# MoE pre-norm gain moved from token-major rows to the dispatched expert input, with engine reassignment and load reordering

A Trainium2 kernel in raw Bass, reviewed for correctness before it was run.

## The reference

~~~python
import jax, jax.numpy as jnp
from jax import lax
import numpy as np
D_MODEL = 1024
BATCH = 1
SEQ = 256
DEPTH = 1
DEC_BATCH = 8
DEC_SEQ = 4
PAST_LEN = 2048
PAGE_SIZE = 128
RW_HEADS = 8
RW_HEAD_DIM = 64
RW_WIDTH = RW_HEADS * RW_HEAD_DIM
DECAY_LORA = 64
ICLR_LORA = 64
GATE_LORA = 128
RW_PROJ = 3 * RW_WIDTH + DECAY_LORA + ICLR_LORA + GATE_LORA
GN_EPS = 64e-5
CONV_WIDTH = D_MODEL - RW_WIDTH
CONV_GROUPS = 8
CONV_K = 31
LN_EPS = 1e-5
MIX_WIDTH = RW_WIDTH + CONV_WIDTH
IN_PROJ = RW_PROJ + 2 * CONV_WIDTH
N_MEM = 256
X_HEADS = 4
X_HEAD_DIM = D_MODEL // X_HEADS
ATTN_SCALE = X_HEAD_DIM ** -0.5
N_EXPERTS = 32
TOP_K = 4
D_EXPERT = D_MODEL
SWIGLU_LIMIT = 7.0
SWIGLU_ALPHA = 1.702
NORM_EPS = 1e-5
kernel_name = "hybrid_rwkv7_conformer_memxattn_moe_step"
def rms_norm(x, g):
    xf = x.astype(jnp.float32)
    y = xf * lax.rsqrt(jnp.mean(xf * xf, axis=-1, keepdims=True) + NORM_EPS)
    return (y * g.astype(jnp.float32)).astype(x.dtype)
def _wkv7_step(S, inp):
    r_t, d_t, k_t, v_t, a_t, b_t = inp
    sa = jnp.einsum('bhij,bhj->bhi', S, a_t)
    S = S * d_t[:, :, None, :] + sa[..., None] * b_t[:, :, None, :] + v_t[..., None] * k_t[:, :, None, :]
    y = jnp.einsum('bhij,bhj->bhi', S, r_t)
    return S, y
def rwkv7_group(p, prev, s0, mu, w0, w_dup, a0, a_up, g_up, k_k, k_a, r_k, gn_g, gn_b):
    B, T, _ = p.shape
    H, N = RW_HEADS, RW_HEAD_DIM
    f32 = jnp.float32
    ps = jnp.concatenate([prev[:, None, :], p[:, :-1, :]], axis=1)
    z = p + mu * (ps - p)
    c1, c2, c3 = RW_WIDTH, 2 * RW_WIDTH, 3 * RW_WIDTH
    c4 = c3 + DECAY_LORA
    c5 = c4 + ICLR_LORA
    r, k, v = z[..., :c1], z[..., c1:c2], z[..., c2:c3]
    wd, ad, gd = z[..., c3:c4], z[..., c4:c5], z[..., c5:]
    w = -jax.nn.softplus(-(w0 + jnp.tanh(wd) @ w_dup)) - 0.5
    a = jax.nn.sigmoid(a0 + ad @ a_up)
    g = jax.nn.sigmoid(gd) @ g_up
    heads = lambda t: t.reshape(B, T, H, N).astype(f32)
    r, w, k, v, a = heads(r), heads(w), heads(k), heads(v), heads(a)
    kk = k * k_k.reshape(H, N).astype(f32)
    kk = kk / jnp.maximum(jnp.sqrt(jnp.sum(kk * kk, axis=-1, keepdims=True)), 1e-12)
    k = k * (1.0 + (a - 1.0) * k_a.reshape(H, N).astype(f32))
    decay = jnp.exp(-jnp.exp(w))
    xs = tuple(jnp.moveaxis(t, 1, 0) for t in (r, decay, k, v, -kk, kk * a))
    s_fin, y = lax.scan(_wkv7_step, s0.astype(f32), xs)
    y = jnp.moveaxis(y, 0, 1)
    mean = jnp.mean(y, axis=-1, keepdims=True)
    var = jnp.mean(jnp.square(y - mean), axis=-1, keepdims=True)
    yn = (y - mean) * lax.rsqrt(var + GN_EPS) * gn_g.reshape(H, N).astype(f32) + gn_b.reshape(H, N).astype(f32)
    bonus = jnp.sum(r * k * r_k.astype(f32), axis=-1, keepdims=True) * v
    out = ((yn + bonus).reshape(B, T, RW_WIDTH) * g.astype(f32)).astype(p.dtype)
    return out, p[:, -1, :], s_fin.astype(s0.dtype)
def conv_group(p, buf, dw_w, dw_b, ln_g, ln_b):
    u = p[..., :CONV_WIDTH] * jax.nn.sigmoid(p[..., CONV_WIDTH:])
    ext = jnp.concatenate([buf.astype(u.dtype), u], axis=1)
    c = lax.conv_general_dilated(ext, dw_w[:, None, :].astype(u.dtype), window_strides=(1,), padding='VALID',
                                 dimension_numbers=('NWC', 'WIO', 'NWC'),
                                 feature_group_count=CONV_WIDTH) + dw_b
    cf = c.astype(jnp.float32)
    mean = jnp.mean(cf, axis=-1, keepdims=True)
    var = jnp.mean(jnp.square(cf - mean), axis=-1, keepdims=True)
    cn = (cf - mean) * lax.rsqrt(var + LN_EPS) * ln_g.astype(jnp.float32) + ln_b.astype(jnp.float32)
    return jax.nn.silu(cn).astype(p.dtype), ext[:, -(CONV_K - 1):, :]
def memory_kv(mem, g_mem, w_mk, w_mv):
    B = mem.shape[0]
    m = rms_norm(mem, g_mem)
    k = (m @ w_mk).reshape(B, N_MEM, X_HEADS, X_HEAD_DIM)
    v = (m @ w_mv).reshape(B, N_MEM, X_HEADS, X_HEAD_DIM)
    return k, v
def cross_attn(h, mk, mv, w_q, w_o):
    B, T, _ = h.shape
    f32 = jnp.float32
    q = (h @ w_q).reshape(B, T, X_HEADS, X_HEAD_DIM)
    s = jnp.einsum('bthd,bmhd->bhtm', q.astype(f32), mk.astype(f32)) * ATTN_SCALE
    pr = jax.nn.softmax(s, axis=-1)
    o = jnp.einsum('bhtm,bmhd->bthd', pr, mv.astype(f32)).reshape(B, T, D_MODEL).astype(h.dtype)
    return o @ w_o
def moe(h, w_router, b_router, w_gate, b_gate, w_up, b_up, w_down, b_down):
    B, T, D = h.shape
    t = h.reshape(B * T, D)
    logits = (t @ w_router + b_router).astype(jnp.float32)
    top_v, top_i = lax.top_k(logits, TOP_K)
    probs = jax.nn.softmax(top_v, axis=-1)
    comb = jnp.sum(jax.nn.one_hot(top_i, N_EXPERTS, dtype=jnp.float32) * probs[..., None], axis=1)
    y = jnp.zeros((B * T, D), jnp.float32)
    for e in range(N_EXPERTS):
        gate = jnp.minimum(t @ w_gate[e] + b_gate[e], SWIGLU_LIMIT)
        up = jnp.clip(t @ w_up[e] + b_up[e], -SWIGLU_LIMIT, SWIGLU_LIMIT)
        hid = (up + 1.0) * gate * jax.nn.sigmoid(gate * SWIGLU_ALPHA)
        y = y + comb[:, e:e + 1] * (hid @ w_down[e] + b_down[e]).astype(jnp.float32)
    return y.astype(h.dtype).reshape(B, T, D)
def layer(x, mk, mv, prev, s0, buf, lw):
    h = rms_norm(x, lw['g_mix'])
    p = h @ lw['w_in']
    rw, new_prev, new_s = rwkv7_group(p[..., :RW_PROJ], prev, s0, lw['mu_shift'], lw['w0'], lw['w_decay_up'],
                                      lw['a0'], lw['w_iclr_up'], lw['w_glora_up'], lw['k_k'], lw['k_a'],
                                      lw['r_k'], lw['gn_g'], lw['gn_b'])
    cv, new_buf = conv_group(p[..., RW_PROJ:], buf, lw['dw_w'], lw['dw_b'], lw['cln_g'], lw['cln_b'])
    x = x + jnp.concatenate([rw, cv], axis=-1) @ lw['w_out']
    x = x + cross_attn(rms_norm(x, lw['g_xattn']), mk, mv, lw['w_q'], lw['w_o'])
    x = x + moe(rms_norm(x, lw['g_moe']), lw['w_router'], lw['b_router'], lw['w_moe_gate'], lw['b_moe_gate'],
                lw['w_moe_up'], lw['b_moe_up'], lw['w_moe_down'], lw['b_moe_down'])
    return x, new_prev, new_s, new_buf
def setup_inputs(seed: int = 0) -> dict:
    key = jax.random.key(seed)
    ks = iter(jax.random.split(key, 64))
    nrm = lambda shape, s: jax.random.normal(next(ks), shape, jnp.float32) * s
    L, D, E, F = DEPTH, D_MODEL, N_EXPERTS, D_EXPERT
    return {
        'x_prompt': nrm((BATCH, SEQ, D), 1.0),
        'x_sample': nrm((DEC_BATCH, DEC_SEQ, D), 1.0),
        'mem_prompt': nrm((BATCH, N_MEM, D), 1.0),
        'state_shift': nrm((L, DEC_BATCH, RW_PROJ), 1.0),
        'state_wkv': nrm((L, DEC_BATCH, RW_HEADS, RW_HEAD_DIM, RW_HEAD_DIM), 1.0),
        'state_conv': nrm((L, DEC_BATCH, CONV_K - 1, CONV_WIDTH), 0.5),
        'cache_mem_k': nrm((L, DEC_BATCH, N_MEM, X_HEADS, X_HEAD_DIM), 1.0),
        'cache_mem_v': nrm((L, DEC_BATCH, N_MEM, X_HEADS, X_HEAD_DIM), 1.0),
        'g_mix': 1.0 + nrm((L, D), 0.02),
        'w_in': nrm((L, D, IN_PROJ), D ** -0.5),
        'mu_shift': jax.random.uniform(next(ks), (L, RW_PROJ), jnp.float32, 0.0, 1.0),
        'w0': jax.random.uniform(next(ks), (L, RW_WIDTH), jnp.float32, -6.0, -0.5),
        'w_decay_up': nrm((L, DECAY_LORA, RW_WIDTH), 0.1),
        'a0': nrm((L, RW_WIDTH), 0.1),
        'w_iclr_up': nrm((L, ICLR_LORA, RW_WIDTH), 0.5 * ICLR_LORA ** -0.5),
        'w_glora_up': nrm((L, GATE_LORA, RW_WIDTH), GATE_LORA ** -0.5),
        'k_k': 0.85 + nrm((L, RW_WIDTH), 0.02),
        'k_a': 1.0 + nrm((L, RW_WIDTH), 0.02),
        'r_k': nrm((L, RW_HEADS, RW_HEAD_DIM), 0.1),
        'gn_g': 1.0 + nrm((L, RW_WIDTH), 0.02),
        'gn_b': nrm((L, RW_WIDTH), 0.01),
        'dw_w': nrm((L, CONV_K, CONV_WIDTH), CONV_K ** -0.5),
        'dw_b': nrm((L, CONV_WIDTH), 0.01),
        'cln_g': 1.0 + nrm((L, CONV_WIDTH), 0.02),
        'cln_b': nrm((L, CONV_WIDTH), 0.01),
        'w_out': nrm((L, MIX_WIDTH, D), MIX_WIDTH ** -0.5),
        'g_xattn': 1.0 + nrm((L, D), 0.02),
        'g_mem': 1.0 + nrm((L, D), 0.02),
        'w_q': nrm((L, D, D), D ** -0.5),
        'w_mk': nrm((L, D, D), D ** -0.5),
        'w_mv': nrm((L, D, D), D ** -0.5),
        'w_o': nrm((L, D, D), D ** -0.5),
        'g_moe': 1.0 + nrm((L, D), 0.02),
        'w_router': nrm((L, D, E), D ** -0.5),
        'b_router': nrm((L, E), 0.01),
        'w_moe_gate': nrm((L, E, D, F), D ** -0.5),
        'b_moe_gate': nrm((L, E, F), 0.01),
        'w_moe_up': nrm((L, E, D, F), D ** -0.5),
        'b_moe_up': nrm((L, E, F), 0.01),
        'w_moe_down': nrm((L, E, F, D), F ** -0.5),
        'b_moe_down': nrm((L, E, D), 0.01),
        'g_final': 1.0 + nrm((D,), 0.02),
    }
def reference(x_prompt, x_sample, mem_prompt, state_shift, state_wkv, state_conv, cache_mem_k, cache_mem_v,
              g_mix, w_in, mu_shift, w0, w_decay_up, a0, w_iclr_up, w_glora_up, k_k, k_a, r_k, gn_g, gn_b,
              dw_w, dw_b, cln_g, cln_b, w_out, g_xattn, g_mem, w_q, w_mk, w_mv, w_o,
              g_moe, w_router, b_router, w_moe_gate, b_moe_gate, w_moe_up, b_moe_up, w_moe_down, b_moe_down,
              g_final):
    bp = x_prompt.shape[0]
    dt = x_prompt.dtype
    xp, xs = x_prompt, x_sample
    sh_p_l, wkv_p_l, cv_p_l, mk_p_l, mv_p_l = [], [], [], [], []
    sh_s_l, wkv_s_l, cv_s_l = [], [], []
    for l in range(DEPTH):
        lw = dict(g_mix=g_mix[l], w_in=w_in[l], mu_shift=mu_shift[l], w0=w0[l], w_decay_up=w_decay_up[l],
                  a0=a0[l], w_iclr_up=w_iclr_up[l], w_glora_up=w_glora_up[l], k_k=k_k[l], k_a=k_a[l],
                  r_k=r_k[l], gn_g=gn_g[l], gn_b=gn_b[l], dw_w=dw_w[l], dw_b=dw_b[l], cln_g=cln_g[l],
                  cln_b=cln_b[l], w_out=w_out[l], g_xattn=g_xattn[l], w_q=w_q[l], w_o=w_o[l],
                  g_moe=g_moe[l], w_router=w_router[l], b_router=b_router[l], w_moe_gate=w_moe_gate[l],
                  b_moe_gate=b_moe_gate[l], w_moe_up=w_moe_up[l], b_moe_up=b_moe_up[l],
                  w_moe_down=w_moe_down[l], b_moe_down=b_moe_down[l])
        mk_p, mv_p = memory_kv(mem_prompt, g_mem[l], w_mk[l], w_mv[l])
        prev0 = jnp.zeros((bp, RW_PROJ), dt)
        s00 = jnp.zeros((bp, RW_HEADS, RW_HEAD_DIM, RW_HEAD_DIM), dt)
        buf0 = jnp.zeros((bp, CONV_K - 1, CONV_WIDTH), dt)
        xp, sh_p, wkv_p, cv_p = layer(xp, mk_p, mv_p, prev0, s00, buf0, lw)
        xs, sh_s, wkv_s, cv_s = layer(xs, cache_mem_k[l], cache_mem_v[l], state_shift[l], state_wkv[l],
                                      state_conv[l], lw)
        sh_p_l.append(sh_p); wkv_p_l.append(wkv_p); cv_p_l.append(cv_p)
        mk_p_l.append(mk_p); mv_p_l.append(mv_p)
        sh_s_l.append(sh_s); wkv_s_l.append(wkv_s); cv_s_l.append(cv_s)
    y_prompt = rms_norm(xp, g_final)
    y_sample = rms_norm(xs, g_final)
    return (y_prompt, y_sample,
            jnp.stack(sh_p_l), jnp.stack(wkv_p_l), jnp.stack(cv_p_l), jnp.stack(mk_p_l), jnp.stack(mv_p_l),
            jnp.stack(sh_s_l), jnp.stack(wkv_s_l), jnp.stack(cv_s_l))
_drawn_inputs = setup_inputs
def setup_inputs(seed=0):
    import zlib
    import numpy as np
    out = dict(_drawn_inputs(seed))
    spreads = {}
    factors = {'k_k': 8.415,
     'gn_b': 8.0,
     'dw_b': 2.865,
     'g_mem': 3.112,
     'b_moe_gate': 8.0,
     'b_moe_up': 8.0,
     'b_moe_down': 8.0,
     'g_final': 8.241,
     'k_a': 2.718,
     'gn_g': 3.227,
     'cln_b': 3.576}
    for name, (base, spread) in spreads.items():
        noise = np.random.default_rng([zlib.crc32(name.encode()), seed]).standard_normal(out[name].shape)
        drawn = base * np.exp(spread * noise) if base else spread * noise
        out[name] = __import__('jax').numpy.asarray(drawn.astype(out[name].dtype))
    for name, factor in factors.items():
        out[name] = (out[name] * factor).astype(out[name].dtype)
    return out
~~~

## The kernel before

This version passed the check below.

Parts that the change does not touch are left out, as marked.

~~~python
from contextlib import ExitStack
import concourse.bass as bass
from concourse import mybir
F32 = mybir.dt.float32
I32 = mybir.dt.int32
ALU = mybir.AluOpType
ACT = mybir.ActivationFunctionType
AX = mybir.AxisListType
P = 128
D = 1024
KT = D // P
SEQ = 256
NB, NT = 8, 4
TOK = SEQ + NB * NT
TT = 3
NE, TOPK = 32, 4
CAP = 64
ROUNDS = -(-TOK // CAP)
PAIRS = NE // 2
SLOTS = 6
RW = 14
CT = 4
TAPS = 31
PEXT = 1 + SEQ + NB * (1 + NT)
EXT = TAPS - 1 + SEQ + NB * (TAPS - 1 + NT)
CH = 64
NC = 5
TW = NC * CH
MEM = 256
XH = 4
KAPPA = 0.6065306597126334
LEVELS = (2, 4, 8, 16, 32)
W_IN_ORDER = (12, 13, 4, 5, 6, 7, 14, 18, 15, 19, 16, 20, 17, 21, 0, 1, 2, 3, 8, 9, 10, 11)
VEC = dict(g_mix=0, g_mem=8, g_x=16, g_moe=24, mu=32, w0=46, a0=50, k_k=54, k_a=58, r_k=62, gn_g=66, gn_b=70,
           dw_b=74, cln_g=78, cln_b=82, dw_w=86)
VECW = 86 + CT * TAPS
CONST = dict(ident=(0, 128), ones=(128, 128), before=(256, 128), mean64=(384, 128), iota=(512, 64), istack=(576, 64),
             causal=(640, 128), causal_s=(768, 128), levels=(896, 6 * 64), of_sample=(1280, 8), not_sample=(1288, 8),
             valid=(1296, 3))
CONSTW = 1300
FRONT = ([("w_in", n, n % 2) for n in range(6)] + [("w_mk", n, n) for n in range(2)] + [("w_mv", n, n) for n in range(2)]
# ... lines 42 to 44 left out
FIRST_SLOT = 2
FRONT_FILLS = [sum(f[2] == i for f in FRONT) for i in range(SLOTS)]
# ... lines 47 to 50 left out
def build(nc, A, O):
    with ExitStack() as ctx:
        def sb(name, shape, dt=F32):
            return ctx.enter_context(nc.sbuf_tensor(name, shape, dt))
        def sem(name):
            return ctx.enter_context(nc.semaphore(name))
# ... lines 57 to 65 left out
        SLOT = 4 * D
# ... lines 67 to 81 left out
        PC = sb("PC", [P, CT, NC - 1])
# ... lines 83 to 97 left out
        QK = part(arena, 12984, NC, CT, 3 * CH)
        Vtok = part(arena, 16824, NC, CT, CH)
        gate = part(arena, 18104, CT, TW)
        QR = part(arena, 19384, CT, NC, 3 * CH)
        lora_wa = part(arena, 19384, 512)
        lora_g = part(arena, 19384 + 512, 512)
        shift_in = part(arena, 19384 + 1024, RW, NB)
        tlora = part(arena, 19384 + 1152, 2, TW)
        q = part(arena, 19384, KT, TOK)
        xsq = part(arena, 12984, KT, TOK)
        probs = part(arena, 12984, 8, MEM)
        probsT = part(arena, 15032, 2, 8, P)
        osam = part(arena, 17080, MEM)
        ssam = part(arena, 10752, NB, MEM)
        ssamT = part(arena, 2304, 2 * NB, P)
        rs_mem = tmp2[:, 0, 0:MEM]
        x_tok = part(arena, 0, TT, D)
        h_tok = part(arena, 3072, TT, D)
        g_row = arena[:, 6144:7168]
        gf_row = arena[:, 7168:8192]
        xe = part(arena, 8448, KT, 2, CAP)
        gmin = arena[:, 9472:9984]
        sig = arena[:, 9984:10496]
        b_gate = arena[0:NE, 10752:11776]
        b_up = arena[0:NE, 11776:12800]
        b_down = arena[0:NE, 12800:13824]
        ug = arena[:, 14336:14848]
        hid = arena[:, 14848:15360]
        hexT = part(arena, 15360, 4, 2, CAP)
        ye = (arena[:, 15872:16384], arena[:, 13824:14336])
        gT = part(arena, 16384, 2, TT * P)
        pick = part(arena, 17152, TT, 2, CAP)
        wpick = part(arena, 17536, TT, 2, 2, CAP)
        combT = arena[0:NE, 18304:18688]
        one_e = part(arena, 18688, 2, CAP)[0:NE]
        w_r = part(arena, 18816, KT, NE)
        b_r = arena[:, 19072:19104]
        logit = part(arena, 19104, TT, NE)
# ... lines 136 to 143 left out
        need = arena[:, 19844:19847]
        esum = arena[:, 19847:19850]
        ntop = arena[:, 19850:19853]
        ssq = arena[:, 19853:19856]
        sqx = part(arena, 20152, KT, TT * P)
        rstd = ssq
        load = arena[:, 19856:19857]
        load_i = sb("load_i", [P, 1], I32)
        y = x_tok
        before, iota, valid = C("before"), C("iota"), C("valid")
        pext = part(scratch, 0, RW, PEXT)
        z = part(scratch, 4160, RW, TW)
        sw = part(scratch, 8640, CT, TW)
        cum = part(scratch, 9920, CT, TW)
        Pm = part(scratch, 11200, CT, TW)
        Pinv = part(scratch, 12480, CT, TW)
        Pex = part(scratch, 13760, CT, TW)
        rmask = Pex
        iclr = part(scratch, 15040, CT, TW)
        bt = part(scratch, 0, CT, TW)
        kt = part(scratch, 1280, CT, TW)
        QS = part(scratch, 1280, CT, CH)
        S0s = part(scratch, 5120, CT, NB, CH)
        LT = part(scratch, 2560, NC, CT, P)
        X = part(scratch, 5120, NC, CT, P)
        XT = part(scratch, 7680, NC, CT, P)
# ... lines 170 to 176 left out
        WY = part(scratch, 16128, CT, CH)
# ... lines 178 to 185 left out
        ps = ctx.enter_context(nc.psum_tensor("ps", [P, 8, 512], F32))
        psX = ps[:, 0:2, :].rearrange("p b f -> p (b f)")
        psY = ps[:, 2:4, :].rearrange("p b f -> p (b f)")
        psG, psU, psD, psT = (ps[:, b, :] for b in (4, 5, 6, 7))
        psP = [psX, psY]
        INV = NC + (len(LEVELS) - 1) * (NC - 1)
        NAMES = """x_in2 router_in wr_ready xsq down_done sum_ps x_in const_in mem_in lora_in shift_ld ext_ld state_ld sq_done log root kk_max h_done mem_h
            pool_i p_ps p_out z_done convgate u_done tl lora_ps sw_done a_done g_done kk_done scan cumex exps pc_done
            mk_ps mk_out mv_ps mv_out prep mix_b v_ps v_out cm_ps cm_out tok_ps tok_out lt_copied x0t x0_ps x0_out
            m_ready z_ps z_out xz_ps x_add xt_ps xt_out ws_ps ws_out u_ps u_out ys_ps s_out y_out st_ps s0_out
            sf_ps wf um_ready sd_ps snew yc cc cnorm csig mix_done
            conv wout_ps xres q_ps q_out s_ps s_max s_exp s_norm pt_ps pt_out o_ps o_out
            sk_ps ss_max ss_exp ss_norm st2_ps st2_out sv_ps so_out so_ps oT_out wo_ps xres2 osent conv_sent state_sent dve_c
            small_in xt_done xt_out2 ssq_done logit_ps max_done exp_done mask_done pos_ps
            route_ready
            pick_ready disp_done xe_ready one_ready gate_done g_ready sig_ready up_done wpickT_done gT_ready hid_ready hT_done hT_ready
            ye_ready scat_done y_added fin_ssq out_ready out_sent round_pos pool_c dve_m""".split()
        S = {n: sem(n) for n in NAMES}
        slot_in = [sem(f"slot_in{i}") for i in range(SLOTS)]
        slot_free = [sem(f"slot_free{i}") for i in range(SLOTS)]
        block = ctx.enter_context(nc.Block())
        def counted(eng):
            n = {}
# ... lines 209 to 218 left out
                ins.then_inc(self.s, 1)
                self.n += 1
                self.eng.wait_ge(self.s, self.base + self.n)
        @block.sync
        def _(sp):
            sp.dma_start(xT[:, 0:4, :], A["xT"][:, 0:4, :]).then_inc(S["x_in"], 16)
            sp.dma_start(xT[:, 4:, :], A["xT"][:, 4:, :]).then_inc(S["x_in2"], 16)
            sp.dma_start(const[:, :], A["const"]).then_inc(S["const_in"], 16)
            sp.dma_start(vec[:, :], A["vec"]).then_inc(S["const_in"], 16)
            sp.dma_start(memT, A["memT"]).then_inc(S["mem_in"], 16)
            sp.dma_start(shift_in, A["shift"]).then_inc(S["shift_ld"], 16)
            def fill(name, n, *waits):
                i, _ = front_fill(name, n)
                for s, v in waits:
                    sp.wait_ge(S[s], v)
                src = A[name][n]
                dst = part(ring, i * SLOT, src.shape[1])
                sp.dma_start(dst, src).then_inc(slot_in[i], 16)
            fill("w_in", 0)
            fill("w_in", 1)
            sp.dma_start(lora_wa, A["lora_wa"]).then_inc(S["lora_in"], 16)
            sp.dma_start(lora_g, A["lora_g"]).then_inc(S["lora_in"], 16)
            for c in range(CT):
                sp.dma_start(ext[:, c, TAPS - 1 + SEQ:].rearrange("p (b t) -> p b t", b=NB)[:, :, 0:TAPS - 1],
                             A["conv"][:, c, :, :]).then_inc(S["ext_ld"], 16)
            for n in range(2, 6):
                fill("w_in", n, ("p_ps", 4 * (n - 1)))
            fill("w_mk", 0, ("p_ps", 20))
            fill("w_mk", 1, ("p_ps", 22))
# ... lines 248 to 253 left out
            sp.wait_ge(S["mix_done"], 2)
            sp.dma_start(w_r, A["w_router"]).then_inc(S["router_in"], 16)
            sp.dma_start(b_r, A["b_router"].broadcast_to([P, NE])).then_inc(S["router_in"], 16)
            fill("w_q", 0)
            fill("w_q", 1, ("osent", 16 * 3))
# ... lines 259 to 262 left out
            fill("cache_k", 3, ("wout_ps", 8))
            fill("cache_v", 0, ("q_ps", 4))
            fill("cache_v", 1, ("q_ps", 8))
            fill("cache_v", 2, ("sk_ps", 1))
            fill("cache_v", 3, ("sk_ps", 2))
            fill("w_o", 0, ("sk_ps", 3))
            fill("w_o", 1, ("sk_ps", 4))
            sp.wait_ge(S["oT_out"], 1)
            sp.wait_ge(S["o_out"], 1)
            for dst, name in ((g_row, "g_moe_row"), (gf_row, "g_final_row")):
                sp.dma_start(dst, A[name].broadcast_to([P, dst.shape[1]])).then_inc(S["small_in"], 16)
            for dst, name in ((b_gate, "b_gate"), (b_up, "b_up"), (b_down, "b_down")):
                sp.dma_start(dst, A[name]).then_inc(S["small_in"], 16)
            MATRICES = ((A["w_gate"], 0), (A["w_up"], 0), (A["w_gate"], 1), (A["w_up"], 1), (A["w_down"], 0), (A["w_down"], 1))
            last_front = [("wo_ps", 4), ("wo_ps", 8)] + [("sv_ps", n + 1) for n in range(4)]
            def experts(q, s, first):
                for n, (w, p) in enumerate(MATRICES):
                    for c in range(2):
                        i = (FIRST_SLOT + 2 * n + c) % SLOTS
                        if first and n < 3:
# ... lines 283 to 297 left out
            for j in range(TT):
                sp.wait_ge(S["out_ready"], j + 1)
                sp.dma_start(O["y"][:, j, :], h_tok[:, j, :]).then_inc(S["out_sent"], 16)
            sp.wait_ge(S["out_sent"], 16 * TT)
            sp.wait_ge(S["osent"], 16 * 3)
# ... lines 303 to 312 left out
        def _(pool):
# ... lines 314 to 322 left out
            tell("pool_i", g.memset(rmask[:, :, SEQ:TW].rearrange("p c (n t) -> p c n t", t=NT)[:, :, :, 0:1], 0.0), False)
            pool.wait_ge(S["shift_ld"], 16)
            tell("pool_i", g.tensor_copy(pext[:, :, 1 + SEQ:].rearrange("p c (b t) -> p c b t", b=NB)[:, :, :, 0:1],
                                         shift_in.unsqueeze(3)))
            pool.wait_ge(S["p_out"], 2 * RW)
            tell("pool_i", g.tensor_copy(shift_out[:, :, 0:1], pext[:, :, SEQ:SEQ + 1]), False)
            tell("pool_i", g.tensor_copy(shift_out[:, :, 1:].unsqueeze(3),
                                         pext[:, :, 1 + SEQ:].rearrange("p c (b t) -> p c b t", b=NB)[:, :, :, NT:NT + 1]))
            pool.dma_start(O["shift"], shift_out[:, :, :]).then_inc(S["conv_sent"], 16)
            pool.wait_ge(S["exps"], 1)
            tell("pc_done", g.tensor_copy(PC[:, :, :].unsqueeze(3),
# ... lines 334 to 362 left out
        def _(pe):
# ... lines 364 to 453 left out
            H = [slice(0, CH), slice(CH, P)]
# ... lines 455 to 538 left out
            for n in range(NC - 1):
                pe.wait_ge(S["s0_out"], n) if n else pe.wait_ge(S["lt_copied"], 3)
                W, Y = (lambda o, c: ps[o, 0, c * CH:(c + 1) * CH]), (lambda o, c: ps[o, 2, c * P:(c + 1) * P])
# ... lines 542 to 561 left out
            R = [slice(0, NB * NT), slice(CH, CH + NB * NT)]
# ... lines 563 to 596 left out
            for c in (1, 2, 3, 0):
                if c == 0:
                    pe.wait_ge(S["root"], 4)
                last = mm(ps[:, c, 0:TOK], mean64, yT[:, c, 0:TOK])
            last.then_inc(S["sum_ps"], 1)
# ... lines 602 to 606 left out
            for part_, ks in enumerate((range(CT, KT), range(CT))):
                pe.wait_ge(S["mix_done"], part_ + 1)
                for m in range(KT):
                    if m == 4 and not part_:
                        pe.wait_ge(S["root"], 5)
                    i, f = front_fill("w_out", m // 4)
                    pe.wait_ge(slot_in[i], 16 * (f + 1))
# ... lines 614 to 679 left out
            pe.wait_ge(S["router_in"], 32)
            pe.wait_ge(S["wr_ready"], 1)
            def route(k):
                pe.wait_ge(S["xres2"], k + 1)
                for j in range(TT):
                    nc.tensor.matmul(psT[:, j * NE:(j + 1) * NE], xT[:, k, j * P:(j + 1) * P], w_r[:, k, :],
                                     start=(k == 0 and j == 0), stop=(k == KT - 1), skip_group_check=True)
                pe.wait_ge(S["xsq"], k + 1)
                for j in range(TT):
                    last = nc.tensor.matmul(psT[:, TT * NE + j:TT * NE + j + 1], sqx[:, k, j * P:(j + 1) * P], ones[:, 0:1],
                                            start=False, stop=(k == KT - 1), skip_group_check=True)
                return last
            for n in range(2):
                linear("w_o", n, mix, TOK, range(6), "wo_ps", 4 * n, lambda m: ("xres2", m + 1),
                       after=lambda m: route(m - 1) if m else None)
            route(KT - 1).then_inc(S["logit_ps"], 1)
            for j in range(TT):
                if j == 2:
                    pe.wait_ge(S["xt_out2"], 1)
                for k in range(KT):
                    last = nc.tensor.transpose(psP[j % 2][:, k * P:(k + 1) * P], xT[:, k, j * P:(j + 1) * P], ident)
                last.then_inc(S["xt_done"], 1)
            pe.wait_ge(S["mask_done"], 1)
            for j in range(TT):
                for i in range(j + 1):
                    nc.tensor.matmul(psG[:, j * NE:(j + 1) * NE], ones if i < j else before, mask[:, i, :],
                                     start=(i == 0), stop=(i == j))
            for i in range(TT):
                last = nc.tensor.matmul(psG[:, TT * NE:(TT + 1) * NE], ones, mask[:, i, :],
                                        start=(i == 0), stop=(i == TT - 1))
            last.then_inc(S["pos_ps"], 1)
            pe.wait_ge(S["small_in"], 16 * 5)
            pe.wait_ge(S["route_ready"], 1)
            n = pe.value_load(load_i[0:1, 0:1], min_val=0, max_val=TOK)
            def product(ps, lhs, slots, fill, bias, done, swap=False):
                at = [slice(CAP * (h ^ swap), CAP * (h ^ swap) + CAP) for h in range(2)]
                for k in range(KT):
                    i = (FIRST_SLOT + slots + k // 4) % SLOTS
                    if k % 4 == 0:
                        pe.wait_ge(slot_in[i], 16 * (fill + 1 + FRONT_FILLS[i]))
                    for h in range(2):
# ... lines 721 to 728 left out
            def step(r, q, s):
# ... lines 730 to 738 left out
                def scatter():
                    pe.wait_ge(S["ye_ready"], 2 * s + 2)
                    for j in range(TT):
                        if j == 2:
                            pe.wait_ge(S["y_added"], 3 * s + 4)
                        for h in range(2):
                            last = nc.tensor.matmul(psP[(j + 1) % 2][:, h * 512:(h + 1) * 512], gT[:, h, j * P:(j + 1) * P],
                                                    ye[h], start=True, stop=True)
                        last.then_inc(S["scat_done"], 1)
                pe.wait_ge(S["pick_ready"], r * (PAIRS + 1) + q + 1)
                pe.wait_ge(S["y_added"], 3 * s + 2)
                for k in range(KT):
                    for j in range(TT):
                        last = nc.tensor.matmul(psX[:, k * P:(k + 1) * P], h_tok[:, j, k * P:(k + 1) * P],
                                                pick[:, j, :, :], start=(j == 0), stop=(j == TT - 1))
                last.then_inc(S["disp_done"], 1)
                pe.wait_ge(S["y_added"], 3 * s + 3)
                for p in range(2):
                    for j in range(TT):
# ... lines 758 to 760 left out
                pe.wait_ge(S["one_ready"], s + 1)
                pe.wait_ge(S["xe_ready"], s + 1)
                product(psG, in_xe(0), 0, 2 * s, (one_e[:, 0, :], b_gate), "gate_done")
                product(psU, in_xe(0), 2, 2 * s, (one_e[:, 0, :], b_up), "up_done")
# ... lines 765 to 778 left out
        def _(act):
            a = nc.scalar
            tell = counted(act)
            def copy(out, in_, scale=1.0):
                return a.activation(out, in_, ACT.Copy, scale=scale)
            act.wait_ge(S["x_in"], 16)
            a.activation(mix[:, 0:4, :], xT[:, 0:4, 0:TOK], ACT.Square)
            act.wait_ge(S["x_in2"], 16)
            tell("sq_done", a.activation(mix[:, 4:, :], xT[:, 4:, 0:TOK], ACT.Square), False)
            act.wait_ge(S["mem_in"], 16)
            tell("sq_done", a.activation(part(arena, 4352, KT, MEM), memT, ACT.Square), False)
            def inv_root(need, out, in_, scale, eps_at=None):
# ... lines 791 to 899 left out
            act.wait_ge(S["pt_ps"], 1)
            tell("pt_out", copy(probsT.rearrange("p m u a -> p (m u a)"), ps[:, 0:4, :].rearrange("p b f -> p (b f)")), False)
            act.wait_ge(S["ss_max"], 1)
            tell("ss_exp", a.activation(ssam, ssam, ACT.Exp, scale=1.0 / 16, bias=amax[:, 8:9], accum_out=asum[:, 8:9]), False)
            act.wait_ge(S["o_ps"], 1)
            tell("o_out", copy(mix[:, :, 0:SEQ], ps[:, 0:4, :].rearrange("p h (d t) -> p (h d) t", d=2)), False)
            act.wait_ge(S["st2_ps"], 1)
            tell("st2_out", copy(ssamT.rearrange("p j a -> p (j a)"), ps[:, 4:8, :].rearrange("p b f -> p (b f)")), False)
            act.wait_ge(S["sv_ps"], 4)
            tell("so_out", copy(osam, ps[:, 4, 0:MEM]), False)
            act.wait_ge(S["so_ps"], 1)
            for d in range(2):
                last = copy(mix.rearrange("p (h d) t -> p h d t", d=2)[:, :, d, SEQ:TOK],
                            ps[:, 5, d * P:(d + 1) * P].rearrange("p (h t) -> p h t", h=XH))
            tell("oT_out", last, False)
            for m in range(KT):
                act.wait_ge(S["xres2"], m + 1)
                tell("xsq", a.activation(sqx[:, m, :], xT[:, m, :], ACT.Square), False)
            inv_root((S["logit_ps"], 1), rstd, psT[:, TT * NE:TT * NE + TT], 1.0 / D, 0)
            for j in range(TT):
                act.wait_ge(S["xt_done"], j + 1)
                nc.scalar.activation(x_tok[:, j, :], psP[j % 2][:, :], ACT.Copy).then_inc(S["xt_out2"], 1)
            act.wait_ge(S["max_done"], 1)
            for j in range(TT):
                nc.scalar.activation(comb[:, j, 0:NE], logit[:, j, :], ACT.Exp, bias=ntop[:, j:j + 1]).then_inc(S["exp_done"], 1)
            act.wait_ge(S["route_ready"], 1)
            n = act.value_load(load_i[0:1, 0:1], min_val=0, max_val=TOK)
            def step(r, q, s):
                act.wait_ge(S["disp_done"], s + 1)
                nc.scalar.activation(xe[:, :, :, :].rearrange("p k a c -> p (k a c)"), psX, ACT.Copy).then_inc(S["xe_ready"], 1)
                act.wait_ge(S["wpickT_done"], s + 1)
                nc.scalar.activation(gT[:, :, :], psY.rearrange("p (a t) -> p a t", a=2)[:, :, 0:TT * P], ACT.Copy).then_inc(S["gT_ready"], 1)
                for p in range(2):
                    st = 2 * s + p
                    act.wait_ge(S["g_ready"], st + 1)
                    nc.scalar.activation(sig, gmin, ACT.Sigmoid, scale=1.702).then_inc(S["sig_ready"], 1)
                    act.wait_ge(S["hT_done"], st + 1)
                    nc.scalar.activation(hexT.rearrange("p a b c -> p (a b c)"), psT, ACT.Copy).then_inc(S["hT_ready"], 1)
                    act.wait_ge(S["down_done"], st + 1)
                    for h in range(2):
                        o = slice(CAP * (h ^ p), CAP * (h ^ p) + CAP)
                        last = nc.scalar.activation(ye[h][o], psD[o], ACT.Copy)
                    last.then_inc(S["ye_ready"], 1)
            rounds(act, n, step)
            act.wait_ge(S["fin_ssq"], 1)
            for j in range(TT):
                nc.scalar.activation(h_tok[:, j, :], y[:, j, :], ACT.Square,
                                     accum_out=ssq[:, j:j + 1]).then_inc(S["ssq_done"], 1)
            inv_root((S["ssq_done"], 3), ssq, ssq, 1.0 / D, 0)
        @block.vector
        def _(dve):
# ... lines 951 to 958 left out
            MUL, ADD, SUB = ALU.mult, ALU.add, ALU.subtract
# ... lines 960 to 962 left out
            def norm(n, src, out, rs, w, g, done):
                dve.wait_ge(S["root"], n)
                for k in range(KT):
                    tell(done, stt(out[:, k, 0:w], src[:, k, 0:w], V(g, k), rs, MUL, MUL), False)
            norm(1, xT, hT, rs[:, :], TOK, "g_mix", "h_done")
            dve.wait_ge(S["h_done"], KT)
            norm(2, memT, memT, rs_mem, MEM, "g_mem", "mem_h")
            def shift(lo, hi):
                pe3 = pext[:, lo:hi, 1 + SEQ:].rearrange("p c (b t) -> p c b t", b=NB)
                tell("dve_c", tt(z[:, lo:hi, 0:SEQ], pext[:, lo:hi, 0:SEQ], pext[:, lo:hi, 1:1 + SEQ], SUB), False)
# ... lines 973 to 1026 left out
            link(stt(kmod, kmod, 1.0, z[:, 4:8, :], ADD, MUL))
            dve.wait_ge(S["root"], 3)
            link(tt(kk, kk, tmp, MUL))
            dve.wait_ge(S["exps"], 3)
# ... lines 1031 to 1122 left out
            tell("snew", tt(S0f, S0f, ps[:, 4:8, :], ADD), False)
            dve.wait_ge(S["root"], 4)
            link(tt(cv, cv, rsb, MUL))
            for c in range(CT):
# ... lines 1127 to 1133 left out
            S0c = S0s.rearrange("p c b i -> p (c b) i")
            tell("snew", tt(S0c, S0c, PCs[:, :, :].rearrange("p c b -> p (c b)").unsqueeze(2).broadcast_to([P, CT * NB, CH]), MUL), False)
            dve.wait_ge(S["root"], 5)
            link(tt(y0, y0, t2[:, :, 0:TOK], MUL))
            for c in range(CT):
                last = v.tensor_scalar(y0[:, c, :], y0[:, c, :], V("gn_g", c), V("gn_b", c), MUL, ADD)
            link(last)
            link(tt(y0, y0, mix[:, 0:CT, :], ADD))
            tell("mix_done", tt(mix[:, 0:CT, :], y0, gate[:, :, 0:TOK], MUL))
            for m in range(KT):
                dve.wait_ge(S["wout_ps"], m + 1)
                tell("xres", tt(xT[:, m, 0:TOK], xT[:, m, 0:TOK], ps[:, m, 0:TOK], ADD))
            norm(6, xT, hT, rs[:, :], TOK, "g_x", "h_done")
            dve.wait_ge(S["router_in"], 32)
            tell("wr_ready", tt(w_r, w_r, vec[:, VEC["g_moe"]:VEC["g_moe"] + KT].unsqueeze(2).broadcast_to([P, KT, NE]), MUL), False)
            dve.wait_ge(S["s_ps"], 1)
            link(v.tensor_reduce(amax[:, 0:8], ps[:, 0:4, :].rearrange("p h (t m) -> p (h t) m", t=2), AX.X, ALU.max))
            tell("s_max", v.tensor_scalar(amax[:, 0:8], amax[:, 0:8], -1.0 / 16, None, MUL))
            dve.wait_ge(S["s_exp"], 8)
            link(v.reciprocal(asum[:, 0:8], asum[:, 0:8]))
            tell("s_norm", tt(probs, probs, asum[:, 0:8].unsqueeze(2).broadcast_to([P, 8, MEM]), MUL))
            dve.wait_ge(S["sk_ps"], 4)
            dve.wait_ge(S["conv_sent"], 16 * 9)
            link(tt(ssam, ps[:, 4:8, :].rearrange("p n (b m) -> p (n b) m", b=2),
                              C("not_sample").unsqueeze(2).broadcast_to([P, NB, MEM]), ADD))
            flat_s = ssam.rearrange("p b m -> p (b m)")
            link(v.tensor_reduce(amax[:, 8:9], flat_s, AX.X, ALU.max))
# ... lines 1161 to 1167 left out
            link = Chain(dve, S["dve_m"])
            dve.wait_ge(S["root"], 7)
            dve.wait_ge(S["logit_ps"], 1)
            for j in range(TT):
                nc.vector.scalar_tensor_tensor(logit[:, j, :], psT[:, j * NE:(j + 1) * NE], rstd[:, j:j + 1], b_r,
                                               ALU.mult, ALU.add).then_inc(S["dve_m"], 1)
            link.n += 3
            dve.wait_ge(S["dve_m"], link.n)
# ... lines 1176 to 1178 left out
            dve.wait_ge(S["dve_m"], link.n)
            nc.vector.tensor_scalar(ntop, top8[:, :, 0], -1.0, None, ALU.mult).then_inc(S["max_done"], 1)
            v4 = top8[:, :, 3].unsqueeze(2).broadcast_to([P, TT, NE])
            nc.vector.tensor_tensor(over[:, :, :], logit[:, :, :], v4, ALU.is_gt).then_inc(S["dve_m"], 1)
            nc.vector.tensor_tensor(tie[:, :, :], logit[:, :, :], v4, ALU.is_equal).then_inc(S["dve_m"], 1)
# ... lines 1184 to 1187 left out
            for j in range(TT):
                nc.vector.tensor_tensor_scan(tiecum[:, j, :], zero, tie[:, j, :], 0.0, ALU.mult, ALU.add).then_inc(S["dve_m"], 1)
            link.n += 4
            dve.wait_ge(S["dve_m"], link.n)
            link(nc.vector.tensor_scalar(need, need, -1.0, 4.0, ALU.mult, ALU.add))
            for j in range(TT):
                link(nc.vector.scalar_tensor_tensor(tie[:, j, :], tiecum[:, j, :], need[:, j:j + 1], tie[:, j, :], ALU.is_le, ALU.mult))
            link(nc.vector.tensor_tensor(mask[:, :, :], over[:, :, :], tie[:, :, :], ALU.add))
            nc.vector.tensor_tensor(mask[:, :, :], mask[:, :, :], valid.unsqueeze(2).broadcast_to([P, TT, NE]), ALU.mult).then_inc(S["mask_done"], 1)
            dve.wait_ge(S["mask_done"], 1)
            dve.wait_ge(S["xt_out2"], 3)
            dve.wait_ge(S["small_in"], 16 * 5)
            for j in range(TT):
                nc.vector.scalar_tensor_tensor(h_tok[:, j, :], x_tok[:, j, :], rstd[:, j:j + 1], g_row,
                                               ALU.mult, ALU.mult).then_inc(S["y_added"], 1)
            dve.wait_ge(S["exp_done"], 3)
            link(nc.vector.tensor_tensor(comb[:, :, 0:NE], comb[:, :, 0:NE], mask[:, :, :], ALU.mult))
            link(nc.vector.tensor_reduce(esum, comb[:, :, 0:NE], AX.X, ALU.add))
            link(nc.vector.tensor_scalar(esum, esum, 1e-30, None, ALU.max))
            link(nc.vector.reciprocal(esum, esum))
            link(nc.vector.tensor_tensor(comb[:, :, 0:NE], comb[:, :, 0:NE], esum.unsqueeze(2).broadcast_to([P, TT, NE]), ALU.mult))
            dve.wait_ge(S["pos_ps"], 1)
            link(nc.vector.scalar_tensor_tensor(pos[:, :, 0:NE], psG[:, 0:TT * NE].rearrange("p (j e) -> p j e", e=NE), 1.0,
                                           mask[:, :, :], ALU.add, ALU.mult))
            nc.vector.tensor_scalar(pos[:, :, 0:NE], pos[:, :, 0:NE], CAP - 1.0, None, ALU.add).then_inc(S["dve_m"], 1)
            nc.vector.tensor_reduce(load, psG[:, TT * NE:(TT + 1) * NE], AX.X, ALU.max).then_inc(S["dve_m"], 1)
            link.n += 2
# ... lines 1215 to 1219 left out
            PICKS, LINKS = 2, 4
            per_round = (PAIRS + 1) * PICKS + PAIRS * LINKS
            def make_pick(q, link):
                for p in range(2):
                    nc.vector.tensor_tensor(pick[:, :, p, :], iota[:, 0:CAP].unsqueeze(1).broadcast_to([P, TT, CAP]),
                                            pos[:, :, bass.ds(2 * q + p, 1)].broadcast_to([P, TT, CAP]), ALU.is_equal).then_inc(S["dve_m"], 1)
                link.n += 2
                dve.wait_ge(S["dve_m"], link.base + link.n)
                for p in range(2):
                    for h in range(2):
                        last = nc.vector.tensor_tensor(wpick[:, :, h, h ^ p, :], pick[:, :, p, :],
                                                       comb[:, :, bass.ds(2 * q + p, 1)].broadcast_to([P, TT, CAP]), ALU.mult)
                last.then_inc(S["pick_ready"], 1)
            def next_round(r):
                nc.vector.tensor_scalar(pos[:, :, 0:NE], pos[:, :, 0:NE], -float(CAP), None, ALU.add).then_inc(S["round_pos"], 1)
                dve.wait_ge(S["round_pos"], r + 1)
                make_pick(0, Chain(dve, S["dve_m"], base + r * per_round))
            def step(r, q, s):
                link = Chain(dve, S["dve_m"], base + r * per_round + PICKS + q * (PICKS + LINKS))
                for p in range(2):
                    last = nc.vector.tensor_copy(one_e[:, p, :], ident[0:NE, bass.ds(2 * q + p, 1)].broadcast_to([NE, CAP]))
                last.then_inc(S["one_ready"], 1)
                def gate(p):
                    dve.wait_ge(S["gate_done"], 2 * s + p + 1)
                    nc.vector.tensor_scalar(gmin, psG, 7.0, None, ALU.min).then_inc(S["g_ready"], 1)
                def swiglu(p):
                    dve.wait_ge(S["g_ready"], 2 * s + p + 1)
                    dve.wait_ge(S["up_done"], 2 * s + p + 1)
                    link(nc.vector.tensor_scalar(ug, psU, 7.0, -7.0, ALU.min, ALU.max))
                    link(nc.vector.scalar_tensor_tensor(ug, ug, 1.0, gmin, ALU.add, ALU.mult))
                    dve.wait_ge(S["sig_ready"], 2 * s + p + 1)
                    nc.vector.tensor_tensor(hid, ug, sig, ALU.mult).then_inc(S["hid_ready"], 1)
                gate(0)
                swiglu(0)
# ... lines 1254 to 1257 left out
                for j in range(TT):
                    dve.wait_ge(S["scat_done"], 3 * s + j + 1)
                    nc.vector.tensor_tensor(y[:, j, :], y[:, j, :], psP[(j + 1) % 2][:, :], ALU.add).then_inc(S["y_added"], 1)
            rounds(dve, n, step, next_round)
            nc.vector.tensor_copy(load, load_i[:, :]).then_inc(S["fin_ssq"], 1)
            dve.wait_ge(S["root"], 8)
            for j in range(TT):
                nc.vector.scalar_tensor_tensor(h_tok[:, j, :], y[:, j, :], rstd[:, j:j + 1], gf_row, ALU.mult, ALU.mult).then_inc(S["out_ready"], 1)
def constants():
    import numpy as np
# ... lines 1268 to 1290 left out
def kernel(**inputs):
# ... lines 1292 to 1300 left out
    xT = np.zeros((P, KT, TT * P), f)
    xT[:, :, 0:TOK] = np.concatenate([a["x_prompt"][0], a["x_sample"].reshape(-1, D)]).T.reshape(KT, P, TOK).transpose(1, 0, 2)
    w_in = a["w_in"][0].reshape(KT, P, -1, P)
    w_in = w_in[:, :, list(W_IN_ORDER), :]
    fills = [w_in[:, :, 4 * n:4 * n + 4, :].transpose(1, 0, 2, 3).reshape(P, -1) for n in range(6)]
    vec = np.concatenate([cols(a[n][0]) for n in ("g_mix", "g_mem", "g_xattn", "g_moe", "mu_shift", "w0", "a0", "k_k", "k_a")]
                         + [cols(a["r_k"].reshape(-1))] + [cols(a[n][0]) for n in ("gn_g", "gn_b", "dw_b", "cln_g", "cln_b")]
                         + [a["dw_w"][0].reshape(TAPS, CT, P).transpose(2, 1, 0).reshape(P, -1)], axis=1)
    arr = {
        "xT": xT, "const": constants(), "vec": vec,
        "memT": a["mem_prompt"][0].T.reshape(KT, P, MEM).transpose(1, 0, 2),
        "lora_wa": np.concatenate([a["w_decay_up"][0], a["w_iclr_up"][0]]), "lora_g": a["w_glora_up"][0],
        "shift": a["state_shift"][0].reshape(NB, RW, P).transpose(2, 1, 0),
        "conv": a["state_conv"][0].reshape(NB, TAPS - 1, CT, P).transpose(3, 2, 0, 1),
        "states": a["state_wkv"][0].reshape(NB, CT, 2, CH, CH).transpose(2, 4, 1, 0, 3).reshape(P, CT, NB, CH),
        "w_mk": halves(a["w_mk"][0]), "w_mv": halves(a["w_mv"][0]), "w_out": halves(a["w_out"][0]),
        "w_q": halves(a["w_q"][0]), "w_o": halves(a["w_o"][0]),
        "cache_k": a["cache_mem_k"][0].reshape(4, 2, MEM, KT, P).transpose(0, 4, 1, 3, 2).reshape(4, P, -1),
        "cache_v": a["cache_mem_v"][0].reshape(4, 2, 2, P, D).transpose(0, 3, 1, 2, 4).reshape(4, P, -1),
        "g_moe_row": a["g_moe"].reshape(1, D), "g_final_row": a["g_final"].reshape(1, D),
        "w_router": a["w_router"][0].reshape(KT, P, NE).transpose(1, 0, 2), "b_router": a["b_router"],
        "b_gate": a["b_moe_gate"][0], "b_up": a["b_moe_up"][0], "b_down": a["b_moe_down"][0],
        "w_gate": a["w_moe_gate"][0], "w_up": a["w_moe_up"][0], "w_down": a["w_moe_down"][0],
    }
    for n in range(6):
        arr[f"w_in{n}"] = fills[n]
    nc = bacc.Bacc("TRN2", target_bir_lowering=False, num_devices=1)
    A, feed = {}, {}
    for k, v in arr.items():
        v = np.ascontiguousarray(v)
        feed["in_" + k] = v
        A[k] = nc.dram_tensor("in_" + k, v.shape, F32, kind="ExternalInput").ap()
    A["w_in"] = [A[f"w_in{n}"] for n in range(6)]
    O = {k: nc.dram_tensor("out_" + k, s, F32, kind="ExternalOutput").ap() for k, s in dict(
        y=(P, TT, D), shift=(P, RW, 1 + NB), conv=(P, CT, 1 + NB, TAPS - 1), state_p=(P, CT, CH),
        state_s=(P, CT, NB, CH), mem_k=(P, KT, MEM), mem_v=(P, 2, D)).items()}
    build(nc, A, O)
    r = run(nc, [feed], core_ids=[0]).results[0]
    y = r["out_y"].transpose(1, 0, 2).reshape(TT * P, D)
    shift = r["out_shift"].transpose(2, 1, 0).reshape(1 + NB, RW * P)
    conv = r["out_conv"].transpose(2, 3, 1, 0).reshape(1 + NB, TAPS - 1, CT * P)
# ... lines 1342 to 1348 left out
~~~

## The change

The change drops the broadcast `g_moe` row and its DMA. ScalarE now writes `h_tok` as x times `rstd` directly from the transposes in PSUM, and the gain is applied per partition when the dispatched tokens are evacuated from `psX` into `xe`. That evacuation moves from ScalarE to VectorE, which takes work off ScalarE inside the expert loop. The first `w_in` fill is also issued ahead of the memory and shift loads so that the first projection can start sooner.

~~~diff
--- before.py
+++ after.py
@@ -112,9 +112,8 @@
         ssamT = part(arena, 2304, 2 * NB, P)
         rs_mem = tmp2[:, 0, 0:MEM]
         x_tok = part(arena, 0, TT, D)
         h_tok = part(arena, 3072, TT, D)
-        g_row = arena[:, 6144:7168]
         gf_row = arena[:, 7168:8192]
         xe = part(arena, 8448, KT, 2, CAP)
         gmin = arena[:, 9472:9984]
         sig = arena[:, 9984:10496]
@@ -149,8 +148,9 @@
         rstd = ssq
         load = arena[:, 19856:19857]
         load_i = sb("load_i", [P, 1], I32)
         y = x_tok
+        g_moe = vec[:, VEC["g_moe"]:VEC["g_moe"] + KT]
         before, iota, valid = C("before"), C("iota"), C("valid")
         pext = part(scratch, 0, RW, PEXT)
         z = part(scratch, 4160, RW, TW)
         sw = part(scratch, 8640, CT, TW)
@@ -195,9 +195,9 @@
             m_ready z_ps z_out xz_ps x_add xt_ps xt_out ws_ps ws_out u_ps u_out ys_ps s_out y_out st_ps s0_out
             sf_ps wf um_ready sd_ps snew yc cc cnorm csig mix_done
             conv wout_ps xres q_ps q_out s_ps s_max s_exp s_norm pt_ps pt_out o_ps o_out
             sk_ps ss_max ss_exp ss_norm st2_ps st2_out sv_ps so_out so_ps oT_out wo_ps xres2 osent conv_sent state_sent dve_c
-            small_in xt_done xt_out2 ssq_done logit_ps max_done exp_done mask_done pos_ps
+            small_in xt_done ssq_done logit_ps max_done exp_done mask_done pos_ps
             route_ready
             pick_ready disp_done xe_ready one_ready gate_done g_ready sig_ready up_done wpickT_done gT_ready hid_ready hT_done hT_ready
             ye_ready scat_done y_added fin_ssq out_ready out_sent round_pos pool_c dve_m""".split()
         S = {n: sem(n) for n in NAMES}
@@ -224,18 +224,18 @@
             sp.dma_start(xT[:, 0:4, :], A["xT"][:, 0:4, :]).then_inc(S["x_in"], 16)
             sp.dma_start(xT[:, 4:, :], A["xT"][:, 4:, :]).then_inc(S["x_in2"], 16)
             sp.dma_start(const[:, :], A["const"]).then_inc(S["const_in"], 16)
             sp.dma_start(vec[:, :], A["vec"]).then_inc(S["const_in"], 16)
-            sp.dma_start(memT, A["memT"]).then_inc(S["mem_in"], 16)
-            sp.dma_start(shift_in, A["shift"]).then_inc(S["shift_ld"], 16)
             def fill(name, n, *waits):
                 i, _ = front_fill(name, n)
                 for s, v in waits:
                     sp.wait_ge(S[s], v)
                 src = A[name][n]
                 dst = part(ring, i * SLOT, src.shape[1])
                 sp.dma_start(dst, src).then_inc(slot_in[i], 16)
             fill("w_in", 0)
+            sp.dma_start(memT, A["memT"]).then_inc(S["mem_in"], 16)
+            sp.dma_start(shift_in, A["shift"]).then_inc(S["shift_ld"], 16)
             fill("w_in", 1)
             sp.dma_start(lora_wa, A["lora_wa"]).then_inc(S["lora_in"], 16)
             sp.dma_start(lora_g, A["lora_g"]).then_inc(S["lora_in"], 16)
             for c in range(CT):
@@ -268,10 +268,9 @@
             fill("w_o", 0, ("sk_ps", 3))
             fill("w_o", 1, ("sk_ps", 4))
             sp.wait_ge(S["oT_out"], 1)
             sp.wait_ge(S["o_out"], 1)
-            for dst, name in ((g_row, "g_moe_row"), (gf_row, "g_final_row")):
-                sp.dma_start(dst, A[name].broadcast_to([P, dst.shape[1]])).then_inc(S["small_in"], 16)
+            sp.dma_start(gf_row, A["g_final_row"].broadcast_to([P, D])).then_inc(S["small_in"], 16)
             for dst, name in ((b_gate, "b_gate"), (b_up, "b_up"), (b_down, "b_down")):
                 sp.dma_start(dst, A[name]).then_inc(S["small_in"], 16)
             MATRICES = ((A["w_gate"], 0), (A["w_up"], 0), (A["w_gate"], 1), (A["w_up"], 1), (A["w_down"], 0), (A["w_down"], 1))
             last_front = [("wo_ps", 4), ("wo_ps", 8)] + [("sv_ps", n + 1) for n in range(4)]
@@ -694,9 +693,9 @@
                        after=lambda m: route(m - 1) if m else None)
             route(KT - 1).then_inc(S["logit_ps"], 1)
             for j in range(TT):
                 if j == 2:
-                    pe.wait_ge(S["xt_out2"], 1)
+                    pe.wait_ge(S["y_added"], 1)
                 for k in range(KT):
                     last = nc.tensor.transpose(psP[j % 2][:, k * P:(k + 1) * P], xT[:, k, j * P:(j + 1) * P], ident)
                 last.then_inc(S["xt_done"], 1)
             pe.wait_ge(S["mask_done"], 1)
@@ -707,9 +706,9 @@
             for i in range(TT):
                 last = nc.tensor.matmul(psG[:, TT * NE:(TT + 1) * NE], ones, mask[:, i, :],
                                         start=(i == 0), stop=(i == TT - 1))
             last.then_inc(S["pos_ps"], 1)
-            pe.wait_ge(S["small_in"], 16 * 5)
+            pe.wait_ge(S["small_in"], 16 * 4)
             pe.wait_ge(S["route_ready"], 1)
             n = pe.value_load(load_i[0:1, 0:1], min_val=0, max_val=TOK)
             def product(ps, lhs, slots, fill, bias, done, swap=False):
                 at = [slice(CAP * (h ^ swap), CAP * (h ^ swap) + CAP) for h in range(2)]
@@ -915,19 +914,19 @@
             for m in range(KT):
                 act.wait_ge(S["xres2"], m + 1)
                 tell("xsq", a.activation(sqx[:, m, :], xT[:, m, :], ACT.Square), False)
             inv_root((S["logit_ps"], 1), rstd, psT[:, TT * NE:TT * NE + TT], 1.0 / D, 0)
+            act.wait_ge(S["root"], 7)
             for j in range(TT):
                 act.wait_ge(S["xt_done"], j + 1)
-                nc.scalar.activation(x_tok[:, j, :], psP[j % 2][:, :], ACT.Copy).then_inc(S["xt_out2"], 1)
+                copy(x_tok[:, j, :], psP[j % 2][:, :])
+                copy(h_tok[:, j, :], psP[j % 2][:, :], rstd[:, j:j + 1]).then_inc(S["y_added"], 1)
             act.wait_ge(S["max_done"], 1)
             for j in range(TT):
                 nc.scalar.activation(comb[:, j, 0:NE], logit[:, j, :], ACT.Exp, bias=ntop[:, j:j + 1]).then_inc(S["exp_done"], 1)
             act.wait_ge(S["route_ready"], 1)
             n = act.value_load(load_i[0:1, 0:1], min_val=0, max_val=TOK)
             def step(r, q, s):
-                act.wait_ge(S["disp_done"], s + 1)
-                nc.scalar.activation(xe[:, :, :, :].rearrange("p k a c -> p (k a c)"), psX, ACT.Copy).then_inc(S["xe_ready"], 1)
                 act.wait_ge(S["wpickT_done"], s + 1)
                 nc.scalar.activation(gT[:, :, :], psY.rearrange("p (a t) -> p a t", a=2)[:, :, 0:TT * P], ACT.Copy).then_inc(S["gT_ready"], 1)
                 for p in range(2):
                     st = 2 * s + p
@@ -1144,9 +1143,9 @@
                 dve.wait_ge(S["wout_ps"], m + 1)
                 tell("xres", tt(xT[:, m, 0:TOK], xT[:, m, 0:TOK], ps[:, m, 0:TOK], ADD))
             norm(6, xT, hT, rs[:, :], TOK, "g_x", "h_done")
             dve.wait_ge(S["router_in"], 32)
-            tell("wr_ready", tt(w_r, w_r, vec[:, VEC["g_moe"]:VEC["g_moe"] + KT].unsqueeze(2).broadcast_to([P, KT, NE]), MUL), False)
+            tell("wr_ready", tt(w_r, w_r, g_moe.unsqueeze(2).broadcast_to([P, KT, NE]), MUL), False)
             dve.wait_ge(S["s_ps"], 1)
             link(v.tensor_reduce(amax[:, 0:8], ps[:, 0:4, :].rearrange("p h (t m) -> p (h t) m", t=2), AX.X, ALU.max))
             tell("s_max", v.tensor_scalar(amax[:, 0:8], amax[:, 0:8], -1.0 / 16, None, MUL))
             dve.wait_ge(S["s_exp"], 8)
@@ -1194,13 +1193,8 @@
                 link(nc.vector.scalar_tensor_tensor(tie[:, j, :], tiecum[:, j, :], need[:, j:j + 1], tie[:, j, :], ALU.is_le, ALU.mult))
             link(nc.vector.tensor_tensor(mask[:, :, :], over[:, :, :], tie[:, :, :], ALU.add))
             nc.vector.tensor_tensor(mask[:, :, :], mask[:, :, :], valid.unsqueeze(2).broadcast_to([P, TT, NE]), ALU.mult).then_inc(S["mask_done"], 1)
             dve.wait_ge(S["mask_done"], 1)
-            dve.wait_ge(S["xt_out2"], 3)
-            dve.wait_ge(S["small_in"], 16 * 5)
-            for j in range(TT):
-                nc.vector.scalar_tensor_tensor(h_tok[:, j, :], x_tok[:, j, :], rstd[:, j:j + 1], g_row,
-                                               ALU.mult, ALU.mult).then_inc(S["y_added"], 1)
             dve.wait_ge(S["exp_done"], 3)
             link(nc.vector.tensor_tensor(comb[:, :, 0:NE], comb[:, :, 0:NE], mask[:, :, :], ALU.mult))
             link(nc.vector.tensor_reduce(esum, comb[:, :, 0:NE], AX.X, ALU.add))
             link(nc.vector.tensor_scalar(esum, esum, 1e-30, None, ALU.max))
@@ -1238,8 +1232,11 @@
                 link = Chain(dve, S["dve_m"], base + r * per_round + PICKS + q * (PICKS + LINKS))
                 for p in range(2):
                     last = nc.vector.tensor_copy(one_e[:, p, :], ident[0:NE, bass.ds(2 * q + p, 1)].broadcast_to([NE, CAP]))
                 last.then_inc(S["one_ready"], 1)
+                dve.wait_ge(S["disp_done"], s + 1)
+                nc.vector.tensor_tensor(xe.rearrange("p k a c -> p k (a c)"), psX.rearrange("p (k t) -> p k t", k=KT),
+                                        g_moe.unsqueeze(2).broadcast_to([P, KT, 2 * CAP]), ALU.mult).then_inc(S["xe_ready"], 1)
                 def gate(p):
                     dve.wait_ge(S["gate_done"], 2 * s + p + 1)
                     nc.vector.tensor_scalar(gmin, psG, 7.0, None, ALU.min).then_inc(S["g_ready"], 1)
                 def swiglu(p):
@@ -1316,9 +1313,9 @@
         "w_mk": halves(a["w_mk"][0]), "w_mv": halves(a["w_mv"][0]), "w_out": halves(a["w_out"][0]),
         "w_q": halves(a["w_q"][0]), "w_o": halves(a["w_o"][0]),
         "cache_k": a["cache_mem_k"][0].reshape(4, 2, MEM, KT, P).transpose(0, 4, 1, 3, 2).reshape(4, P, -1),
         "cache_v": a["cache_mem_v"][0].reshape(4, 2, 2, P, D).transpose(0, 3, 1, 2, 4).reshape(4, P, -1),
-        "g_moe_row": a["g_moe"].reshape(1, D), "g_final_row": a["g_final"].reshape(1, D),
+        "g_final_row": a["g_final"].reshape(1, D),
         "w_router": a["w_router"][0].reshape(KT, P, NE).transpose(1, 0, 2), "b_router": a["b_router"],
         "b_gate": a["b_moe_gate"][0], "b_up": a["b_moe_up"][0], "b_down": a["b_moe_down"][0],
         "w_gate": a["w_moe_gate"][0], "w_up": a["w_moe_up"][0], "w_down": a["w_moe_down"][0],
     }
~~~

## The check

The check is the build for the chip, then a run in the instruction-level simulator with its race detector on. The run must end, and the outputs must be finite and agree with the reference within bounds. The ways it can end:

A. it passes
B. a data race: two accesses to the same memory (SBUF, PSUM or DRAM) that nothing orders, a PSUM bank conflict among them
C. a semaphore race: a wait that different increments can meet, or an increment or clear that is not ordered with a wait and can change what the wait sees
D. deadlock or hang: instructions wait on each other for ever, whether the build finds the cycle, the simulator stops, or the run times out
E. NaN or inf turns up in an output or on the way
F. wrong values: finite, but they differ from the reference by more than the check allows
G. a read of memory that was never written or still holds another tile's data, or an access out of bounds
H. the build refuses the kernel: no space, an operand or instruction that the hardware rules do not allow, or a check of the builder such as low-precision accumulation
I. the chip stops the program with an error

## The review, before the run

**Gain algebra.** Dispatch computes `psX[:, k*P:(k+1)*P]` with `h_tok` as the stationary operand. Partitions are therefore features of tile k, and columns are 2×64 slots. `g_moe = vec[:, 24:32]` holds one column per k, in the layout already used for `w_r`. The operands are `xe` as [128, 8, 128], `psX` as [128, 8, 128] and the gain broadcast to the same shape. Selection is one-hot, so scaling after dispatch gives the same value. The router already has the gain folded into `w_r`, and the residual `x_tok` stays unscaled.

**Operand rules.** The new `tensor_tensor` has one PSUM input and one SBUF input. The Trainium skill's PSUM page allows VectorE at most one PSUM tensor input. `copy(h_tok…, rstd[:, j:j+1])` passes a [128,1] scale to an ACTIVATE, which the ScalarE page describes as a pointer operand. Its use with `ACT.Copy` is the only builder rule not demonstrated in the visible code.

**`rstd` on ScalarE.** ScalarE writes it in the seventh `inv_root` and now reads it back. `act.wait_ge(S["root"], 7)` covers this same-engine dependency. VectorE uses the same count for the logits. Pad tokens have x = 0 and a finite root from the epsilon, so `h_tok` is 0 there.

**`psX`/`psY` during transposes.** The j=2 transpose rewrites `psX`. PE waits `y_added` ≥ 1, which is raised by the second ScalarE read of bank pair 0, so both reads are complete.

**`y_added`, the place that deserves the least trust.** ScalarE now supplies increments 1 to 3, and VectorE supplies the loop's three per step.
- At s=0 PE waits only for 2 before dispatch, yet it reads all three `h_tok` tiles and overwrites `psX`, which j=2 used.
- What closes this is `route_ready`. VectorE raises it after `dve.wait_ge(S["exp_done"], 3)`, and ScalarE issues those exponentials after all three pairs of copies. PE waits `route_ready` before the loop.
- VectorE's first loop increment also follows that `exp_done` wait, so the two engines' increments are ordered and no wait can be met by the wrong one.
- Later counts are unchanged: 3s+2 means the previous step's j=1 add has read `psX`, and 3s+3 means its j=2 add has read `psY`.

**`x_tok` as `y`.** VectorE no longer waits `xt_out2`, but the `exp_done` wait covers the ScalarE writes in program order.

**`h_tok` written earlier.** The columns 3072–6144 overlap `ssamT`. Its PE readers precede the transposes that raise `xt_done`. The output DMAs counted by `osent` are waited on by SP before `fill("w_q", 1)`, and PE consumes that fill before the transposes.

**`small_in`.** Four DMAs remain (`gf_row` and three biases), and PE waits 64. VectorE lost its own wait, but it reads `gf_row` only after the loop. It is ordered through `disp_done`, which PE raises after its `small_in` wait.

**`xe` in the loop.** VectorE waits `disp_done` ≥ s+1. PE's earlier products on `xe` precede that dispatch in its stream. PE waits `xe_ready` ≥ s+1 before the products, and so before scatter j=1 rewrites `psX`. There is one increment per step on each side. The `dve_m` arithmetic is untouched, because the new instruction increments only `xe_ready`.

**Deadlock.** VectorE blocks on dispatch s, which needs `pick_ready` and the previous adds. VectorE issues both earlier in its own stream. `one_ready` is raised before the new wait. ScalarE's step now begins at `wpickT_done`, which PE reaches without needing ScalarE's old `xe` copy. Before the loop, PE's j=2 transpose needs only the first ScalarE pair, which needs `xt_done` 1 and `logit_ps`, both already issued.

**Bank conflicts.** VectorE reads banks 0–1 while PE writes and ScalarE reads banks 2–3. PE writes `psG` only after `xe_ready`.

**Load reorder.** `fill("w_in", 0)` has no waits, and `memT` and `shift_in` keep their own semaphores.

**Removed names.** `g_row` and `xt_out2` have no remaining visible use.

Chances: A 89%, B 3%, C 2%, D 1%, E 0.5%, F 1.5%, G 0.5%, H 2%, I 0.5%.

Forecast: A.

## The result

The version passed the check.

## Why

**Third `h_tok` tile and the `y_added` count.** ScalarE now supplies increments 1 to 3 of `y_added`, where VectorE did before. At s=0 PE waits only `pe.wait_ge(S["y_added"], 3 * s + 2)`, which is 2, and then the dispatch reads all three tiles and overwrites `psX`.

Three lines close the gap. ScalarE issues the exponentials that raise `exp_done` after its copy loop. VectorE has `dve.wait_ge(S["exp_done"], 3)` ahead of the work that leads to `route_ready`. PE has `pe.wait_ge(S["route_ready"], 1)` before the loop. The line that raises `route_ready` is left out, but PE's wait on `pick_ready` rests on the same order: `make_pick` raises it, and VectorE defines and calls that after its `exp_done` wait.

The same chain puts VectorE's first loop increment after ScalarE's third, so each wait is met by the increments meant for it. With the exponentials issued before the copies, the count of 2 would let PE read the third tile while ScalarE writes it.

**Reuse of `psX` by the j=2 transpose.** Each transposed tile in a bank pair now has two ScalarE reads, and only the second carries the increment: `copy(h_tok[:, j, :], psP[j % 2][:, :], rstd[:, j:j + 1]).then_inc(S["y_added"], 1)`. PE waits `pe.wait_ge(S["y_added"], 1)`. An increment on the `x_tok` copy instead would let PE rewrite the banks under the second read.

**`rstd` on its own engine.** ScalarE produces it and now reads it as a scale. The added `act.wait_ge(S["root"], 7)` orders the two. Part of `inv_root` is left out, so it cannot be seen whether an earlier wait there already covers this.

**`x_tok` without a semaphore of its own.** VectorE adds into `y = x_tok` in the loop. The removed `xt_out2` wait is replaced by program order on ScalarE up to `exp_done`.

**`xe` and `psX` in the loop.** VectorE waits `disp_done` ≥ s+1, multiplies, and raises `xe_ready` once per step. PE waits `xe_ready` ≥ s+1 before the products. The PE products of step s precede dispatch s+1 in the PE stream, so `xe` is not overwritten early. Scatter reaches `psX` at j=1, after those products. `one_ready` is raised ahead of the new wait, so the wait does not withhold it from PE.

**`dve_m` totals.** The new multiply increments only `xe_ready`. An increment of `dve_m` there would have put the count ahead of every later base computed from `PICKS + LINKS`, so later waits could pass early.

**`small_in`.** Four DMAs remain and PE waits `16 * 4`. Left at `16 * 5`, PE would never pass. VectorE reads `gf_row` without its own wait and relies on `disp_done` from PE. That needs at least one round, and 288 tokens times 4 picks over 32 experts average 36 per expert, so the maximum load is at least 36; the body of `rounds` is left out, so that a load above zero runs a round is inferred.

**Gain.** After dispatch the partitions are the features of tile k, which matches `g_moe` as one column per k. The router keeps its own gain in `w_r`. A gain left on `h_tok` as well would have applied it twice.

The pass covers build, ordering and values together; no run removes one of these waits, so each slip above is not run. It does not show which waits are redundant, nor whether the change is faster.

## On a chip

The x copy carries no increment, so its reads of PSUM and its write of `x_tok` are taken as finished when a later ScalarE instruction signals; this rests on the code and on the Trainium skill's page "PSUM — Partial Sum Buffer", which calls the ScalarE queue strict FIFO but does not say that an earlier instruction's write has landed when a later one signals. No run on a chip is shown, so collisions, rounding on the hardware and any time saved stay open.

## The review in hindsight

The forecast was right. The deciding step was not taking `y_added` ≥ 2 at its face value. The review saw that the dispatch reads three tiles on a count of two, and then traced `exp_done` to `route_ready` to find what covers the third. It used the same chain to show that two engines incrementing one semaphore cannot meet the wrong wait.

It left the [128,1] scale on `ACT.Copy` as the one builder rule not demonstrated in the visible code; the build accepted it.

There is one small gap. The review ordered the read of `gf_row` "through `disp_done`, which PE raises after its `small_in` wait", but `disp_done` is raised only inside the loop. The argument needs at least one round, which the token and expert counts give and the review did not state.

## What to carry to other kernels

When a semaphore's first increments move to another engine, check each wait whose count is lower than the number of tiles it guards, and find the other wait that covers the rest. When one buffer gains a second reader, check that the release covers every read; an increment on the last read alone relies on the reads being on one engine and finishing in order, or on the last reader having waited for the other reads. When a wait is deleted because another engine already waits, follow the chain to the reader and confirm that a loop on that chain runs at least once.
